# A change to a kernel

A Trainium2 kernel in Tile. Each change is traced through the code before it is run; then its result is given, and at the end why.

## The inputs

From the reference program:

~~~python
D_MODEL = 2048
BATCH = 1
SEQ = 256
DEPTH = 2
N_A_LAYERS = DEPTH // 2
N_B_LAYERS = DEPTH - N_A_LAYERS
SSD_EXPAND = 2
SSD_D_INNER = SSD_EXPAND * D_MODEL
SSD_HEAD_DIM = 64
SSD_N_HEADS = SSD_D_INNER // SSD_HEAD_DIM
SSD_N_GROUPS = 8
SSD_HEADS_PER_GROUP = SSD_N_HEADS // SSD_N_GROUPS
SSD_D_STATE = 128
SSD_CONV_W = 4
SSD_CHUNK = 256
SSD_BC_DIM = SSD_N_GROUPS * SSD_D_STATE
SSD_CONV_DIM = SSD_D_INNER + 2 * SSD_BC_DIM
SSD_IN_DIM = SSD_D_INNER + SSD_CONV_DIM + SSD_N_HEADS
DIL_PATTERNS = ((128, 1), (512, 4), (2048, 16))
DIL_N_GROUPS = len(DIL_PATTERNS)
DIL_HEADS = 8
DIL_HEAD_DIM = 128
DIL_Q_WIDTH = DIL_N_GROUPS * DIL_HEADS * DIL_HEAD_DIM
DIL_OUT_WIDTH = DIL_HEADS * DIL_HEAD_DIM
DIL_IN_DIM = DIL_Q_WIDTH + DIL_OUT_WIDTH
DIL_KV_DIM = 2 * DIL_Q_WIDTH
DIL_BLOCK = 128
DEEPNORM_ALPHA = (2 * DEPTH) ** 0.25
DEEPNORM_BETA = (8 * DEPTH) ** -0.25
LN_EPS = 1e-5
RMS_EPS = 1e-5
kernel_name = "hybrid_yoco_ssd_dilated_alibi_deepnorm"
def setup_inputs(seed: int = 0) -> dict:
    key = jax.random.key(seed)
    ks = jax.random.split(key, 20)
    f32 = jnp.float32
    nA, nB, D = N_A_LAYERS, N_B_LAYERS, D_MODEL
    nrm = lambda k, shp, sc: jax.random.normal(k, shp, f32) * sc
    dt0 = jnp.exp(jax.random.uniform(ks[8], (nA, SSD_N_HEADS), f32,
                                     np.log(1e-3), np.log(1e-1)))
    return {
        "x": nrm(ks[0], (BATCH, SEQ, D), 1.0),
        "c": nrm(ks[1], (BATCH, D), 1.0),
        "ada_w": nrm(ks[2], (DEPTH, D, 3 * D), 0.1 * D ** -0.5),
        "ada_b": nrm(ks[3], (DEPTH, 3 * D), 0.01),
        "ln_g": 1.0 + nrm(ks[4], (DEPTH, D), 0.01),
        "ln_b": nrm(ks[5], (DEPTH, D), 0.01),
        "a_in_w": nrm(ks[6], (nA, D, SSD_IN_DIM), D ** -0.5),
        "a_conv_w": nrm(ks[7], (nA, SSD_CONV_W, SSD_CONV_DIM), SSD_CONV_W ** -0.5),
        "a_conv_b": nrm(ks[9], (nA, SSD_CONV_DIM), 0.01),
        "a_dt_bias": dt0 + jnp.log(-jnp.expm1(-dt0)),
        "a_A_log": jnp.log(jax.random.uniform(ks[10], (nA, SSD_N_HEADS), f32, 1.0, 16.0)),
        "a_D": 1.0 + nrm(ks[11], (nA, SSD_N_HEADS), 0.01),
        "a_norm_g": 1.0 + nrm(ks[12], (nA, SSD_D_INNER), 0.01),
        "a_out_w": nrm(ks[13], (nA, SSD_D_INNER, D), DEEPNORM_BETA * SSD_D_INNER ** -0.5),
        "kv_w": nrm(ks[14], (D, DIL_KV_DIM), D ** -0.5),
        "b_in_w": nrm(ks[15], (nB, D, DIL_IN_DIM), D ** -0.5),
        "b_out_w": nrm(ks[16], (nB, DIL_OUT_WIDTH, D), DEEPNORM_BETA * DIL_OUT_WIDTH ** -0.5),
    }
def setup_inputs(seed=0):
    import zlib
    import numpy as np
    out = dict(_drawn_inputs(seed))
    spreads = {}
    factors = {'ada_b': 6.572, 'ln_g': 4.032, 'ln_b': 3.886, 'a_conv_b': 8.0, 'a_D': 8.0, 'a_norm_g': 8.0}
    for name, (base, spread) in spreads.items():
        noise = np.random.default_rng([zlib.crc32(name.encode()), seed]).standard_normal(out[name].shape)
        drawn = base * np.exp(spread * noise) if base else spread * noise
        out[name] = __import__('jax').numpy.asarray(drawn.astype(out[name].dtype))
    for name, factor in factors.items():
        out[name] = (out[name] * factor).astype(out[name].dtype)
    return out
~~~

## The kernel

This version passes the check below. Lines that stand in the diff are not repeated here, as marked.

~~~python
from contextlib import ExitStack
import numpy as np
import concourse.bass as bass
import concourse.tile as tile
from concourse import mybir
from concourse._compat import with_exitstack
F32 = mybir.dt.float32
F32R = mybir.dt.float32r
I32 = mybir.dt.int32
AF = mybir.ActivationFunctionType
ALU = mybir.AluOpType
AX = mybir.AxisListType
PSUM = bass.MemoryType.PSUM
DRAM = bass.MemoryType.DRAM
P = 128
L = 256
D = 2048
KT = D // P
DI = 4096
G = 8
HPG = 8
NH = 64
H = 8
NG = 3
ALPHA = 4.0 ** 0.25
EPS = 1e-5
# ... lines 27 to 43 stand in the diff
    wp = ctx.enter_context(tc.tile_pool(name="wp", bufs=3))
    act = ctx.enter_context(tc.tile_pool(name="act", bufs=2))
# ... lines 46 to 52 stand in the diff
    nc.sync.dma_start(cc, cst)
    def pv(name):
        a, b = OFF[name]
        return prm[:, a:b]
# ... lines 57 to 68 stand in the diff
        hi = wp.tile([P, 1024], F32R, name="whi")
        S.activation(hi, raw, AF.Copy)
# ... lines 71 to 91 stand in the diff
            for k in range(2):
                kt = 2 * q + k
                for b in range(2):
                    h_, l_ = ahi(kt)[:, b * P:b * P + P], alo(kt)[:, b * P:b * P + P]
# ... lines 96 to 101 stand in the diff
        V.tensor_tensor(dst_lo, val, dst_hi.bitcast(F32), op=ALU.subtract)
    magic = cons.tile([P, 2], I32, name="magic")
    V.memset(magic, 0x5F3759DF)
    def rsqrt(v, tag):
        y = sm.tile([P, 2], F32, name=tag + "y")
        sh = sm.tile([P, 2], I32, name=tag + "s")
        V.tensor_scalar(sh, v.bitcast(I32), 1, None, op0=ALU.logical_shift_right)
        V.tensor_tensor(y.bitcast(I32), magic, sh, op=ALU.subtract)
        t = sm.tile([P, 2], F32, name=tag + "t")
        for _ in range(4):
            V.tensor_tensor(t, y, y, op=ALU.mult)
# ... lines 113 to 161 stand in the diff
        pa = cA.enter_context(tc.tile_pool(name="pa", bufs=1))
# ... lines 163 to 191 stand in the diff
            V.scalar_tensor_tensor(e, vv, -1.0, vv, op0=ALU.mult, op1=ALU.max)
            S.activation(e, e, AF.Exp, scale=-1.0)
            s_ = pe.tile([64, L], F32, name="s_", bufs=1)
            V.tensor_scalar(s_, e, 2.0, None, op0=ALU.add)
            V.reciprocal(s_, s_)
            V.tensor_tensor(s_, s_, e, op=ALU.mult)
            V.tensor_tensor(e, s_, s_, op=ALU.mult)
            q_ = pe.tile([64, L], F32, name="q_", bufs=1)
            V.tensor_scalar(q_, e, 2.0 / 17, 2.0 / 15, op0=ALU.mult, op1=ALU.add)
            for n in (13, 11, 9, 7, 5, 3, 1):
                V.tensor_tensor(q_, q_, e, op=ALU.mult)
                V.tensor_scalar(q_, q_, 2.0 / n, None, op0=ALU.add)
            V.tensor_tensor(q_, q_, s_, op=ALU.mult)
            dtc = pe.tile([64, L], F32, name="dtc", bufs=1)
            V.scalar_tensor_tensor(dtc, vv, 0.0, q_, op0=ALU.max, op1=ALU.add)
            ea = pe.tile([64, 1], F32, name="ea", bufs=1)
            S.activation(ea, pv("alog")[:64], AF.Exp)
            ac = pe.tile([64, L], F32, name="ac", bufs=1)
            V.tensor_scalar(ac, dtc, ea, -1.0, op0=ALU.mult, op1=ALU.mult)
            aT = pe.tile([P, 2, NH], F32, name="aT", bufs=1)
            for src, dst in ((dtc, dtT), (ac, aT)):
                pt = aux.tile([P, 512], F32, name="aux")[:, :128].rearrange("p (b h) -> p b h", b=2)
                for b in range(2):
                    T.transpose(pt[:, b, :], src[:, b * P:b * P + P], ident[:64, :64])
                V.tensor_copy(dst, pt)
            pc = aux.tile([P, 512], F32, name="aux")[:, :128].rearrange("p (b h) -> p b h", b=2)
            T.matmul(pc[:, 0, :], tri, aT[:, 0, :], start=True, stop=True)
# ... lines 219 to 232 stand in the diff
                S.activation(acc, ps, AF.Identity, bias=pv("convb")[:, ct:ct + 1], scale=w[:, 3:4])
                for j in (2, 1, 0):
                    o = 3 - j
# ... lines 236 to 253 stand in the diff
                T.matmul(pcb[:, 256:384], bm[:, P:L], cm_[:, P:L], start=True, stop=True)
                cb = px.tile([P, 384], F32, name="cb")
                V.tensor_tensor(cb, pcb, cbmask, op=ALU.mult)
                segs = []
                for w in range(2):
                    h0 = g * HPG + 4 * w
                    cbc = px.tile([P, 4, L], F32, name="cbc")
                    nc.sync.dma_start(cbc, bass.AP(tensor=cumd.tensor, offset=cumd.offset + h0 * L,
                                                   ap=[[0, P], [L, 4], [1, L]]))
# ... lines 263 to 302 stand in the diff
                        T.matmul(pss[:, b:b + 1], sq[:, i, b * P:b * P + P], ones[:, 0:1],
# ... lines 304 to 335 stand in the diff
            for b in range(2):
                V.bn_aggr(mv[:, b, :], st[b])
            ve = sm.tile([P, 2], F32, name="ve", bufs=1)
            V.tensor_scalar(ve, mv[:, :, 1], EPS, None, op0=ALU.add)
            r = rsqrt(ve, "l")
            nb = sm.tile([P, 2], F32, name="nb", bufs=1)
            V.scalar_tensor_tensor(nb, mv[:, :, 0], -1.0, r, op0=ALU.mult, op1=ALU.mult)
# ... lines 343 to 414 stand in the diff
                nm = sm.tile([P, 1], F32, name="nm")
                V.tensor_reduce(nm, sc, axis=AX.XY, op=ALU.max, negate=True)
                den = sm.tile([P, 1], F32, name="den")
                S.activation(sc, sc, AF.Exp, bias=nm, accum_out=den)
# ... lines 419 to 425 stand in the diff
                    if g == 1:
# ... lines 427 to 454 stand in the diff
            cs_ = slice(512 * c, 512 * c + 512)
            S.activation(u[b][:, cs_], u[b][:, cs_], AF.Identity, bias=nb[:, b:b + 1], scale=r[:, b:b + 1])
            V.tensor_tensor(u[b][:, cs_], u[b][:, cs_], lnt[:, 0, cs_], op=ALU.mult)
            V.tensor_tensor(u[b][:, cs_], u[b][:, cs_], lnt[:, 1, cs_], op=ALU.add)
            nc.sync.dma_start(out[b * P:b * P + P, cs_], u[b][:, cs_])
def _cm(v):
    return v.reshape(-1, P).T
def _pieces(w, ncol=512, k=2):
    K_, N_ = w.shape
    a = w.reshape(K_ // (P * k), k, P, N_ // ncol, ncol)
    return np.ascontiguousarray(a.transpose(3, 0, 2, 1, 4)).reshape(N_ // ncol, K_ // (P * k), P, k * ncol)
def _dt(w):
    a = np.zeros((2, 8, P, P), w.dtype)
    a[..., :64] = w.reshape(2, 8, P, 64)
    return a.transpose(0, 2, 1, 3).reshape(2, P, 1024)
def _layout(x, c, ada_w, ada_b, ln_g, ln_b, a_in_w, a_conv_w, a_conv_b, a_dt_bias,
            a_A_log, a_D, a_norm_g, a_out_w, kv_w, b_in_w, b_out_w):
    f = np.float32
# ... lines 473 to 480 stand in the diff
    put("dsk", _cm(np.repeat(a_D[0], 64)))
    put("dtb", a_dt_bias[0][:, None])
    put("alog", a_A_log[0][:, None])
    put("lng", _cm(ln_g[0]))
    put("lnb", _cm(ln_b[0]))
    cst = np.zeros((P, NCONST), f)
    i = np.arange(P)
    cst[:, CI:CI + 128] = np.eye(P)
# ... lines 489 to 510 stand in the diff
def kernel(**inputs):
    import concourse.bacc as _bacc
    import concourse.tile as _tile
    from concourse import mybir as _mybir
    from concourse.bass_utils import run_bass_kernel_spmd as _run
    laid = _layout(**{k: np.asarray(v) for k, v in inputs.items()})
    nc = _bacc.Bacc("TRN2", target_bir_lowering=False, num_devices=1)
    arrays, args = {}, {}
    for name, a in laid.items():
        a = np.ascontiguousarray(a)
        arrays[f"in_{name}"] = a
        args[name] = nc.dram_tensor(f"in_{name}", a.shape, _mybir.dt.from_np(a.dtype), kind="ExternalInput").ap()
    out = nc.dram_tensor("out", (L, D), _mybir.dt.float32, kind="ExternalOutput").ap()
    with _tile.TileContext(nc) as tc:
        trunk(tc, out=out, **args)
    r = _run(nc, [arrays], core_ids=[0])
    return np.asarray(r.results[0]["out"]).reshape(1, L, D)
~~~

## The check

Each version is built for the chip and then run in the instruction-level simulator with its race detector on. The run must end, and the outputs must be finite and agree with the reference within bounds. A version can fail by a data race, a semaphore race, a deadlock, NaN or inf, wrong values, a read of memory that it has not written, or a refusal by the build. The simulator fills memory that was never written with NaN and refuses most reads of bytes that still belong to an earlier tile. Tile gives a tile its slot at its first write; tiles of one tag take their slots in the order in which the code first writes them, while other ready work may be reordered; a deadlock over slots is found when the kernel is built.

## Change 1, to the kernel above

~~~diff
--- before.py
+++ after.py
@@ -27,17 +27,17 @@
 SCALE = 128.0 ** -0.5
 NEG = -1.0e30
 SLOPES = [2.0 ** (-8.0 * n / 24.0) for n in range(1, 25)]
-_SIZES = [("c", 16), ("adab", 2 * 2 * 16), ("convw", 48 * 4), ("convb", 48), ("normg", 32),
+_SIZES = [("adab", 2 * 3 * 16), ("convw", 48 * 4), ("convb", 48), ("normg", 32),
           ("dsk", 32), ("dtb", 1), ("alog", 1), ("lng", 16), ("lnb", 16)]
 OFF, _o = {}, 0
 for _n, _s in _SIZES:
     OFF[_n] = (_o, _o + _s)
     _o += _s
 NPAR = _o
-CI, CT, CM, CD, CA = 0, 128, 256, 640, 896
-NCONST = 896 + 768
+CI, CT, CM, NCONST = 0, 128, 256, 640
+CD, CA, NBIAS = 0, 256, 256 + 768
 @with_exitstack
-def trunk(ctx, tc, xT, x, par, cst, gateb_row, lnrow, ada, wdt, win, wout, wkv, wbin, wbout, out):
+def trunk(ctx, tc, xT, x, c, par, cst, bias, lnrow, ada, wdt, win, wout, wkv, wbin, wbout, out):
     nc = tc.nc
     V, S, T, PO = nc.vector, nc.scalar, nc.tensor, nc.gpsimd
     cons = ctx.enter_context(tc.tile_pool(name="cons", bufs=1))
@@ -46,7 +46,13 @@
     sm = ctx.enter_context(tc.tile_pool(name="sm", bufs=2))
     dr = ctx.enter_context(tc.tile_pool(name="dr", bufs=2, space=DRAM))
     mm = ctx.enter_context(tc.tile_pool(name="mm", bufs=4, space=PSUM))
-    aux = ctx.enter_context(tc.tile_pool(name="aux", bufs=4, space=PSUM))
+    aux = ctx.enter_context(tc.tile_pool(name="aux", bufs=2, space=PSUM))
+    def bcast(dst, src, off=0):
+        nc.sync.dma_start(dst, bass.AP(tensor=src.tensor, offset=src.offset + off,
+                                       ap=[[0, P], [1, dst.shape[-1]]]))
+    cb_ = cons.tile([P, D], F32, name="cb_")
+    bcast(cb_, c)
+    S.activation(cb_, cb_, AF.Silu)
     prm = cons.tile([P, NPAR], F32, name="prm")
     nc.sync.dma_start(prm, par)
     cc = cons.tile([P, NCONST], F32, name="cc")
@@ -57,12 +63,10 @@
     ident = cc[:, CI:CI + 128]
     tri = cc[:, CT:CT + 128]
     cbmask = cc[:, CM:CM + 384]
-    dmat = cc[:, CD:CD + 256]
-    amask = cc[:, CA:CA + 768].rearrange("p (g k) -> p g k", g=3)
     ones = cons.tile([P, P], F32, name="ones")
     V.memset(ones, 1.0)
     def load_piece(src):
-        raw = wp.tile([P, 1024], F32, name="raw", bufs=5)
+        raw = wp.tile([P, 1024], F32, name="raw", bufs=6)
         nc.sync.dma_start(raw, src)
         return raw
     def split(raw):
@@ -71,21 +75,38 @@
         lo = wp.tile([P, 1024], F32R, name="wlo")
         V.tensor_tensor(lo, raw, hi.bitcast(F32), op=ALU.subtract)
         return hi.rearrange("p (k n) -> p k n", k=2), lo.rearrange("p (k n) -> p k n", k=2)
-    def cm_quad(src, ahi, alo, nk=KT):
-        ps = [mm.tile([P, 2, L], F32, name="acc") for _ in range(2)]
-        for q in range(nk // 2):
-            hi, lo = split(load_piece(src[q]))
-            for k in range(2):
-                kt = 2 * q + k
-                for n in range(4):
-                    o = ps[n // 2][:, n % 2, :]
-                    c = slice(n * P, n * P + P)
-                    first = kt == 0 and n % 2 == 0
-                    T.matmul(o, hi[:, k, c], ahi[:, kt, :], start=first, stop=False, skip_group_check=True)
-                    T.matmul(o, hi[:, k, c], alo[:, kt, :], start=False, stop=False, skip_group_check=True)
-                    T.matmul(o, lo[:, k, c], ahi[:, kt, :], start=False, stop=kt == nk - 1, skip_group_check=True)
+    jobs = []
+    def background(n, every=1):
+        state[0] += n
+        while state[0] >= every and jobs:
+            state[0] -= every
+            jobs.pop(0)()
+    state = [0]
+    def cm_quads(work, ahi, alo, pre=None, rate=(0, 1)):
+        for q in range(KT // 2):
+            if pre:
+                pre(q)
+            for src, ps in work:
+                hi, lo = split(load_piece(src[q]))
+                for k in range(2):
+                    kt = 2 * q + k
+                    for n in range(4):
+                        o = ps[n // 2][:, n % 2, :]
+                        c_ = slice(n * P, n * P + P)
+                        first = kt == 0 and n % 2 == 0
+                        T.matmul(o, hi[:, k, c_], ahi[:, kt, :], start=first, stop=False, skip_group_check=True)
+                        T.matmul(o, hi[:, k, c_], alo[:, kt, :], start=False, stop=False, skip_group_check=True)
+                        T.matmul(o, lo[:, k, c_], ahi[:, kt, :], start=False, stop=kt == KT - 1, skip_group_check=True)
+                background(*rate)
+    def acc_pair(pool=None):
+        return [(pool or mm).tile([P, 2, L], F32, name="acc") for _ in range(2)]
+    def cm_quad(src, ahi, alo, rate=(0, 1)):
+        ps = acc_pair()
+        cm_quads([(src, ps)], ahi, alo, rate=rate)
+        return ps
+    def tiles(ps):
         return [ps[n // 2][:, n % 2, :] for n in range(4)]
-    def tm_chunk(src, ahi, alo, nk=KT):
+    def tm_chunk(src, ahi, alo, nk=KT, rate=(0, 1)):
         ps = [mm.tile([P, 512], F32, name="acc") for _ in range(2)]
         for q in range(nk // 2):
             hi, lo = split(load_piece(src[q]))
@@ -96,6 +117,7 @@
                     T.matmul(ps[b], h_, hi[:, k, :], start=kt == 0, stop=False)
                     T.matmul(ps[b], h_, lo[:, k, :], start=False, stop=False)
                     T.matmul(ps[b], l_, hi[:, k, :], start=False, stop=kt == nk - 1)
+            background(*rate)
         return ps
     def split_act(dst_hi, dst_lo, val, hi_engine=None):
         S.activation(dst_hi, val, AF.Copy)
@@ -113,49 +135,37 @@
             V.scalar_tensor_tensor(t, t, -0.5, v, op0=ALU.mult, op1=ALU.mult)
             V.scalar_tensor_tensor(y, t, 1.5, y, op0=ALU.add, op1=ALU.mult)
         return y
-    cs = cons.tile([P, KT], F32, name="cs")
-    S.activation(cs, pv("c"), AF.Silu)
-    cpad = cons.tile([P, KT, 32], F32, name="cpad")
-    V.memset(cpad, 0.0)
-    V.tensor_copy(cpad[:, :, 0], cs)
-    sc1 = [cons.tile([P, KT], F32, name=f"sc1_{i}") for i in range(2)]
-    sft = [cons.tile([P, KT], F32, name=f"sft_{i}") for i in range(2)]
+    KIND = ("shift", "scale", "gate")
+    mod = [{k: cons.tile([P, KT], F32, name=f"{k}{i}") for k in KIND} for i in range(2)]
+    gated = [dr.tile([D], F32, name=f"gated{i}", bufs=1) for i in range(2)]
     for i in range(2):
-        a = OFF["adab"][0] + 32 * i
-        V.tensor_copy(sft[i], prm[:, a:a + 16])
-        V.tensor_scalar(sc1[i], prm[:, a + 16:a + 32], 1.0, None, op0=ALU.add)
-    gated = [dr.tile([D], F32, name=f"gated_{i}", bufs=1) for i in range(2)]
-    def ada_block(layer, b):
-        ps = aux.tile([P, 512], F32, name="aux")[:, :256]
-        for kt in range(KT):
-            raw = load_piece(ada[layer, b, kt])
-            for j in range(4):
-                T.matmul(ps[32 * j:32 * j + 32, :], cpad[:, kt, :], raw[:, 256 * j:256 * j + 256],
-                         start=kt == 0, stop=kt == KT - 1)
-        row = sm.tile([P, 256], F32, name="row", bufs=1)
-        V.tensor_copy(row, ps)
-        if b < 4:
-            pt = aux.tile([P, 512], F32, name="aux")[:, :256].rearrange("p (a n) -> p a n", a=2)
-            for a in range(2):
-                T.transpose(pt[:, a, :], row[:, a * P:a * P + P], ident)
-            for dst, j0 in ((sc1[layer], 0), (sft[layer], 64)):
-                d = dst[:, 4 * b:4 * b + 4].rearrange("p (j a) -> p a j", a=2)
-                V.tensor_tensor(d, pt[:, :, j0:j0 + 64:32], d, op=ALU.add)
-        else:
-            for j in range(4):
-                n = (b - 4) * 1024 + 256 * j
-                nc.sync.dma_start(gated[layer][n:n + 256][None, :], row[32 * j:32 * j + 1, :])
-    def bcast(dst, src, off=0):
-        nc.sync.dma_start(dst, bass.AP(tensor=src.tensor, offset=src.offset + off,
-                                       ap=[[0, P], [1, dst.shape[-1]]]))
-    def gate_bcast(layer, t):
-        bcast(t, gated[layer])
-        for n in range(4):
-            gb = sm.tile([P, 512], F32, name="xr")
-            bcast(gb, gateb_row, layer * D + 512 * n)
-            c = slice(512 * n, 512 * n + 512)
-            V.scalar_tensor_tensor(t[:, c], t[:, c], 1.0, gb, op0=ALU.add, op1=ALU.add)
-        return t
+        o = OFF["adab"][0] + 48 * i
+        V.tensor_scalar(prm[:, o + 16:o + 48], prm[:, o + 16:o + 48], 1.0, None, op0=ALU.add)
+    def ada_half(layer, kind, ct, half):
+        raw = load_piece(ada[layer, KIND.index(kind), ct, half])
+        d = mod[layer][kind][:, ct:ct + 1]
+        part = sm.tile([P, 1], F32, name="part", bufs=4)
+        V.scalar_tensor_tensor(raw, raw, 1.0, cb_[:, 1024 * half:1024 * half + 1024], op0=ALU.mult, op1=ALU.mult,
+                               accum_out=part if half else d)
+        if half:
+            o = OFF["adab"][0] + 48 * layer + 16 * KIND.index(kind) + ct
+            V.scalar_tensor_tensor(d, part, prm[:, o:o + 1], d, op0=ALU.add, op1=ALU.add)
+    def gate_out(layer):
+        pt = aux.tile([P, 512], F32, name="aux")[:KT, :P]
+        T.transpose(pt, mod[layer]["gate"], ident)
+        row = sm.tile([KT, P], F32, name="row", bufs=1)
+        V.tensor_copy(row, pt)
+        nc.sync.dma_start(gated[layer].rearrange("(k p) -> k p", p=P), row)
+    def queue(layer, kinds):
+        for ct in range(KT):
+            for kind in kinds:
+                for half in range(2):
+                    jobs.append(lambda kind=kind, ct=ct, half=half: ada_half(layer, kind, ct, half))
+        if "gate" in kinds:
+            jobs.append(lambda: gate_out(layer))
+    def drain():
+        while jobs:
+            jobs.pop(0)()
     hhi = act.tile([P, KT, L], F32R, name="actT")
     hlo = act.tile([P, KT, L], F32R, name="actT")
     with ExitStack() as cA:
@@ -163,29 +173,44 @@
         y = [pa.tile([P, 4, L], F32, name=f"y{g}") for g in range(G)]
         dtT = pa.tile([P, 2, NH], F32, name="dtT")
         cumT = pa.tile([P, 2, NH], F32, name="cumT")
+        ncumT = pa.tile([P, 2, NH], F32, name="ncumT")
         cumd = dr.tile([64, L], F32, name="cumd", bufs=1)
         with ExitStack() as cS:
-            pe = cS.enter_context(tc.tile_pool(name="pe", bufs=2))
-            for b in range(4):
-                ada_block(0, b)
-                xb = pe.tile([P, 4, L], F32, name="xt")
-                nc.sync.dma_start(xb, xT[:, 4 * b:4 * b + 4, :])
-                for k in range(4):
-                    kt = 4 * b + k
-                    t = pe.tile([P, L], F32, name="htmp")
-                    V.tensor_scalar(t, xb[:, k, :], sc1[0][:, kt:kt + 1], sft[0][:, kt:kt + 1],
-                                    op0=ALU.mult, op1=ALU.add)
-                    split_act(hhi[:, kt, :], hlo[:, kt, :], t)
-            pd = mm.tile([P, 512], F32, name="acc")[:, :L]
-            for q in range(2):
-                hi, lo = split(load_piece(wdt[q]))
-                hi, lo = (t.rearrange("p k n -> p (k n)").rearrange("p (k n) -> p k n", n=P) for t in (hi, lo))
-                for k in range(8):
-                    kt = 8 * q + k
-                    T.matmul(pd, hi[:, k, :], hhi[:, kt, :], start=kt == 0, stop=False)
-                    T.matmul(pd, hi[:, k, :], hlo[:, kt, :], start=False, stop=False)
-                    T.matmul(pd, lo[:, k, :], hhi[:, kt, :], start=False, stop=kt == KT - 1)
+            px = cS.enter_context(tc.tile_pool(name="px", bufs=2))
+            first = [acc_pair(), acc_pair()]
+            sz0 = px.tile([P, 4, L], F32, name="sz")
+            pd = aux.tile([P, 512], F32, name="aux")[:, :L]
+            with ExitStack() as c0:
+                pe = c0.enter_context(tc.tile_pool(name="pe", bufs=2))
+                ex = c0.enter_context(tc.tile_pool(name="ex", bufs=2, space=PSUM))
+                first.append(acc_pair(ex))
+                xb = {}
+                def h_tiles(q):
+                    if q % 2 == 0:
+                        xb[0] = pe.tile([P, 4, L], F32, name="xt")
+                        nc.sync.dma_start(xb[0], xT[:, 2 * q:2 * q + 4, :])
+                    for kt in (2 * q, 2 * q + 1):
+                        for kind in ("scale", "shift"):
+                            for half in range(2):
+                                ada_half(0, kind, kt, half)
+                        t = pe.tile([P, L], F32, name="htmp")
+                        V.tensor_scalar(t, xb[0][:, kt % 4, :], mod[0]["scale"][:, kt:kt + 1],
+                                        mod[0]["shift"][:, kt:kt + 1], op0=ALU.mult, op1=ALU.add)
+                        split_act(hhi[:, kt, :], hlo[:, kt, :], t)
+                    if q % 4 == 3:
+                        hi, lo = split(load_piece(wdt[q // 4]))
+                        hi, lo = (t.rearrange("p k n -> p (k n)").rearrange("p (k n) -> p k n", n=P) for t in (hi, lo))
+                        for k in range(8):
+                            kt = 2 * q - 6 + k
+                            T.matmul(pd, hi[:, k, :], hhi[:, kt, :], start=kt == 0, stop=False)
+                            T.matmul(pd, hi[:, k, :], hlo[:, kt, :], start=False, stop=False)
+                            T.matmul(pd, lo[:, k, :], hhi[:, kt, :], start=False, stop=kt == KT - 1)
+                cm_quads(list(zip((win[0], win[4], win[12]), first)), hhi, hlo, pre=h_tiles)
+                for w in range(2):
+                    S.activation(sz0[:, 2 * w:2 * w + 2, :], first[2][w], AF.Silu)
             pd = pd[:64]
+            aux2 = cS.enter_context(tc.tile_pool(name="aux2", bufs=2, space=PSUM))
+            pe = px
             vv = pe.tile([64, L], F32, name="vv", bufs=1)
             V.tensor_scalar(vv, pd, pv("dtb")[:64], None, op0=ALU.add)
             e = pe.tile([64, L], F32, name="e", bufs=1)
@@ -219,14 +244,13 @@
             T.matmul(pc[:, 1, :], ones, aT[:, 0, :], start=True, stop=False)
             T.matmul(pc[:, 1, :], tri, aT[:, 1, :], start=False, stop=True)
             V.tensor_copy(cumT, pc)
+            V.tensor_scalar(ncumT, pc, -1.0, None, op0=ALU.mult)
             pr = aux.tile([P, 512], F32, name="aux")[:64, :L]
             for b in range(2):
                 T.transpose(pr[:, b * P:b * P + P], cumT[:, b, :], ident)
             cumr = pe.tile([64, L], F32, name="cumr", bufs=1)
             V.tensor_copy(cumr, pr)
             nc.sync.dma_start(cumd, cumr)
-        with ExitStack() as cS:
-            px = cS.enter_context(tc.tile_pool(name="px", bufs=2))
             def conv(ps, ct, dst):
                 w = pv("convw")[:, 4 * ct:4 * ct + 4]
                 acc = px.tile([P, L], F32, name="cacc", bufs=3)
@@ -236,18 +260,22 @@
                     V.scalar_tensor_tensor(acc[:, o:], ps[:, :L - o], w[:, j:j + 1], acc[:, o:],
                                            op0=ALU.mult, op1=ALU.add)
                 S.activation(dst, acc, AF.Silu)
-            bc = {}
-            for g in range(G):
-                if g % 2 == 0:
-                    ps = cm_quad(win[g // 2], hhi, hlo)
-                    for i in range(2):
-                        bc[g + i] = px.tile([P, 2, L], F32, name="bcm", bufs=3)
-                        conv(ps[2 * i], 32 + g + i, bc[g + i][:, 0, :])
-                        conv(ps[2 * i + 1], 40 + g + i, bc[g + i][:, 1, :])
-                ps = cm_quad(win[4 + g], hhi, hlo)
-                xs = px.tile([P, 4, L], F32, name="xs")
+            xs, bc, sz = {}, {}, {0: sz0}
+            R = (2, 5)
+            def bc_conv(g, ps):
+                for i in range(2):
+                    bc[g + i] = px.tile([P, 2, L], F32, name="bcm", bufs=3)
+                    conv(tiles(ps)[2 * i], 32 + g + i, bc[g + i][:, 0, :])
+                    conv(tiles(ps)[2 * i + 1], 40 + g + i, bc[g + i][:, 1, :])
+            def xs_conv(g, ps):
+                xs[g] = px.tile([P, 4, L], F32, name="xs")
                 for i in range(4):
-                    conv(ps[i], 4 * g + i, xs[:, i, :])
+                    conv(tiles(ps)[i], 4 * g + i, xs[g][:, i, :])
+            def z_gate(g, ps):
+                sz[g] = px.tile([P, 4, L], F32, name="sz")
+                for w in range(2):
+                    S.activation(sz[g][:, 2 * w:2 * w + 2, :], ps[w], AF.Silu)
+            def stage1(g):
                 pcb = aux.tile([P, 512], F32, name="aux")[:, :384]
                 bm, cm_ = bc[g][:, 0, :], bc[g][:, 1, :]
                 T.matmul(pcb[:, 0:256], bm[:, 0:P], cm_, start=True, stop=True)
@@ -263,40 +291,40 @@
                     seg = px.tile([P, 4, 384], F32, name="seg")
                     for hh in range(4):
                         hd = h0 + hh
-                        V.tensor_scalar(seg[:, hh, 0:256], cbc[:, hh, :], cumT[:, 0, hd:hd + 1], 0.0,
-                                        op0=ALU.subtract, op1=ALU.min)
-                        V.tensor_scalar(seg[:, hh, 256:384], cbc[:, hh, P:L], cumT[:, 1, hd:hd + 1], 0.0,
-                                        op0=ALU.subtract, op1=ALU.min)
-                    S.activation(seg, seg, AF.Exp)
-                    V.tensor_tensor(seg, seg, cb[:, None, :].to_broadcast([P, 4, 384]), op=ALU.mult)
+                        S.activation(seg[:, hh, 0:256], cbc[:, hh, :], AF.Exp, bias=ncumT[:, 0, hd:hd + 1])
+                        S.activation(seg[:, hh, 256:384], cbc[:, hh, P:L], AF.Exp, bias=ncumT[:, 1, hd:hd + 1])
+                    V.scalar_tensor_tensor(seg, seg, 1.0, cb[:, None, :].to_broadcast([P, 4, 384]),
+                                           op0=ALU.min, op1=ALU.mult)
                     segs.append(seg)
                 xd = px.tile([P, 2, 512], F32, name="xd", bufs=1)
                 for b in range(2):
                     px_ = aux.tile([P, 512], F32, name="aux")
                     for i in range(4):
-                        T.transpose(px_[:, i * P:i * P + P], xs[:, i, b * P:b * P + P], ident)
+                        T.transpose(px_[:, i * P:i * P + P], xs[g][:, i, b * P:b * P + P], ident)
                     V.tensor_tensor(xd[:, b, :].rearrange("p (h e) -> p h e", h=HPG),
                                     px_.rearrange("p (h e) -> p h e", h=HPG),
                                     dtT[:, b, g * HPG:(g + 1) * HPG, None].to_broadcast([P, HPG, 64]),
                                     op=ALU.mult)
-                pz = cm_quad(win[12 + g], hhi, hlo)
+                return segs, xd
+            def stage2(g, segs, xd):
                 ys = y[g]
-                sq = px.tile([P, 4, L], F32, name="sq", bufs=1)
                 for i in range(4):
-                    py = aux.tile([P, 512], F32, name="aux")[:, :L]
+                    if i % 2 == 0:
+                        pys = aux2.tile([P, 2, L], F32, name="py")
+                    py = pys[:, i % 2, :]
                     for s in range(2):
                         hh = 2 * i + s
                         o = py[64 * s:64 * s + 64, :]
                         e_ = slice(64 * hh, 64 * hh + 64)
-                        T.matmul(o, xd[:, 0, e_], segs[hh // 4][:, hh % 4, 0:256], start=True, stop=False)
-                        T.matmul(o[:, P:L], xd[:, 1, e_], segs[hh // 4][:, hh % 4, 256:384], start=False, stop=True)
+                        seg = segs[hh // 4][:, hh % 4, :]
+                        T.matmul(o, xd[:, 0, e_], seg[:, 0:256], start=True, stop=False)
+                        T.matmul(o[:, P:L], xd[:, 1, e_], seg[:, 256:384], start=False, stop=True)
                     ct = 4 * g + i
-                    sz = px.tile([P, L], F32, name="sz")
-                    S.activation(sz, pz[i], AF.Silu)
-                    V.scalar_tensor_tensor(ys[:, i, :], xs[:, i, :], pv("dsk")[:, ct:ct + 1], py,
+                    V.scalar_tensor_tensor(ys[:, i, :], xs[g][:, i, :], pv("dsk")[:, ct:ct + 1], py,
                                            op0=ALU.mult, op1=ALU.add)
-                    V.tensor_tensor(ys[:, i, :], ys[:, i, :], sz, op=ALU.mult)
-                    S.activation(sq[:, i, :], ys[:, i, :], AF.Square)
+                V.tensor_tensor(ys, ys, sz[g], op=ALU.mult)
+                sq = px.tile([P, 4, L], F32, name="sq", bufs=1)
+                S.activation(sq, ys, AF.Square)
                 pss = aux.tile([P, 512], F32, name="aux")[:, :2]
                 for b in range(2):
                     for i in range(4):
@@ -304,32 +332,45 @@
                                  start=i == 0, stop=i == 3)
                 ms = sm.tile([P, 2], F32, name="ms")
                 V.tensor_scalar(ms, pss, 1.0 / 512, EPS, op0=ALU.mult, op1=ALU.add)
-                rs = rsqrt(ms, "a")
+                return rsqrt(ms, "a")
+            def stage3(g, rs):
                 prs = aux.tile([P, 512], F32, name="aux")[:, :L]
                 for b in range(2):
                     T.matmul(prs[:, b * P:b * P + P], rs[:, b:b + 1].to_broadcast([P, P]), ident,
                              start=True, stop=True)
                 for i in range(4):
                     ct = 4 * g + i
-                    V.scalar_tensor_tensor(ys[:, i, :], ys[:, i, :], pv("normg")[:, ct:ct + 1], prs,
+                    V.scalar_tensor_tensor(y[g][:, i, :], y[g][:, i, :], pv("normg")[:, ct:ct + 1], prs,
                                            op0=ALU.mult, op1=ALU.mult)
-                if g < 2:
-                    ada_block(0, 4 + g)
-                else:
-                    ada_block(1, g - 2)
+            queue(0, ("gate",))
+            queue(1, ("scale", "shift"))
+            bc_conv(0, first[0])
+            xs_conv(0, first[1])
+            rs = None
+            for g in range(G):
+                if g % 2 == 1 and g < G - 1:
+                    bc_conv(g + 1, cm_quad(win[(g + 1) // 2], hhi, hlo, rate=R))
+                if g < G - 1:
+                    xs_conv(g + 1, cm_quad(win[5 + g], hhi, hlo, rate=R))
+                if rs is not None:
+                    stage3(g - 1, rs)
+                st1 = stage1(g)
+                if g < G - 1:
+                    z_gate(g + 1, cm_quad(win[13 + g], hhi, hlo, rate=R))
+                rs = stage2(g, *st1)
+            stage3(G - 1, rs)
         pn = cA.enter_context(tc.tile_pool(name="pn", bufs=1))
-        gate = gate_bcast(0, pn.tile([P, D], F32, name="gate"))
         yhi = [act.tile([P, KT, L], F32R, name="actT") for _ in range(2)]
         ylo = [pn.tile([P, 4, L], F32R, name=f"ylo{g}") for g in range(G)]
         for g in range(G):
             split_act(yhi[g // 4][:, 4 * (g % 4):4 * (g % 4) + 4, :], ylo[g], y[g])
-        u = [act.tile([P, D], F32, name=f"u{b}", bufs=1) for b in range(2)]
+        pu = ctx.enter_context(tc.tile_pool(name="pu", bufs=1, side="right"))
+        u = [pu.tile([P, D], F32, name=f"u{b}") for b in range(2)]
         st = [sm.tile([P, 4, 6], F32, name=f"st{b}", bufs=1) for b in range(2)]
         def residual(n, ps, b, gate_, xres):
             c = slice(512 * n, 512 * n + 512)
-            t = sm.tile([P, 512], F32, name="rt")
-            V.tensor_tensor(t, ps, gate_[:, c], op=ALU.mult)
-            V.scalar_tensor_tensor(u[b][:, c], xres, ALPHA, t, op0=ALU.mult, op1=ALU.add)
+            V.tensor_tensor(gate_[1], ps, gate_[0], op=ALU.mult)
+            V.scalar_tensor_tensor(u[b][:, c], xres, ALPHA, gate_[1], op0=ALU.mult, op1=ALU.add)
             V.bn_stats(st[b][:, n, :], u[b][:, c])
         def ln_scale():
             mv = sm.tile([P, 2, 2], F32, name="mv", bufs=1)
@@ -343,72 +384,101 @@
             return r, nb
         for n in range(4):
             ps = tm_chunk(wout[n], lambda kt: yhi[kt // 16][:, kt % 16, :], lambda kt: ylo[kt // 4][:, kt % 4, :],
-                          nk=2 * KT)
-            for b in range(2):
-                xr = sm.tile([P, 512], F32, name="xr")
+                          nk=2 * KT, rate=(3, 4))
+            gt = pn.tile([P, 512], F32, name="gt", bufs=2)
+            bcast(gt, gated[0], 512 * n)
+            for b in range(2):
+                xr = pn.tile([P, 512], F32, name="xr", bufs=2)
                 nc.sync.dma_start(xr, x[b * P:b * P + P, 512 * n:512 * n + 512])
-                residual(n, ps[b], b, gate, xr)
+                residual(n, ps[b], b, (gt, pn.tile([P, 512], F32, name="rt", bufs=2)), xr)
+        drain()
         r, nb = ln_scale()
         for c in range(4):
             for b in range(2):
                 cs_ = slice(512 * c, 512 * c + 512)
-                S.activation(u[b][:, cs_], u[b][:, cs_], AF.Identity, bias=nb[:, b:b + 1], scale=r[:, b:b + 1])
+                if b == 0:
+                    S.activation(u[b][:, cs_], u[b][:, cs_], AF.Identity, bias=nb[:, b:b + 1], scale=r[:, b:b + 1])
+                else:
+                    V.tensor_scalar(u[b][:, cs_], u[b][:, cs_], r[:, b:b + 1], nb[:, b:b + 1],
+                                    op0=ALU.mult, op1=ALU.add)
     ph = ctx.enter_context(tc.tile_pool(name="ph", bufs=1))
     xhi, xlo = (act.tile([P, KT, L], F32R, name="actT") for _ in range(2))
     h1hi, h1lo = (ph.tile([P, KT, L], F32R, name=n) for n in ("h1hi", "h1lo"))
-    with ExitStack() as cL:
-        pl = cL.enter_context(tc.tile_pool(name="pl", bufs=3))
-        for kt in range(KT):
+    pb = ctx.enter_context(tc.tile_pool(name="pb", bufs=1))
+    hx, lx = (lambda kt: xhi[:, kt, :]), (lambda kt: xlo[:, kt, :])
+    queue(1, ("gate",))
+    def x_tiles(q):
+        for kt in (2 * q, 2 * q + 1):
             pt = aux.tile([P, 512], F32, name="aux")[:, :L]
             for b in range(2):
                 T.transpose(pt[:, b * P:b * P + P], u[b][:, kt * P:kt * P + P], ident)
             t = pl.tile([P, L], F32, name="xtmp")
             S.activation(t, pt, AF.Identity, bias=pv("lnb")[:, kt:kt + 1], scale=pv("lng")[:, kt:kt + 1])
-            V.tensor_copy(xhi[:, kt, :], t)
-            V.tensor_tensor(xlo[:, kt, :], t, xhi[:, kt, :].bitcast(F32), op=ALU.subtract)
-            t2 = pl.tile([P, L], F32, name="htmp")
-            V.tensor_scalar(t2, t, sc1[1][:, kt:kt + 1], sft[1][:, kt:kt + 1], op0=ALU.mult, op1=ALU.add)
-            S.activation(h1hi[:, kt, :], t2, AF.Copy)
-            V.tensor_tensor(h1lo[:, kt, :], t2, h1hi[:, kt, :].bitcast(F32), op=ALU.subtract)
-        lnr = [pl.tile([P, D], F32, name="lnr", bufs=2) for _ in range(2)]
-        for i in range(2):
-            bcast(lnr[i], lnrow, i * D)
-        for b in range(2):
-            PO.tensor_tensor(u[b], u[b], lnr[0], op=ALU.mult)
-            PO.tensor_tensor(u[b], u[b], lnr[1], op=ALU.add)
-    pb = ctx.enter_context(tc.tile_pool(name="pb", bufs=2))
-    hx, lx = (lambda kt: xhi[:, kt, :]), (lambda kt: xlo[:, kt, :])
+            split_act(xhi[:, kt, :], xlo[:, kt, :], t)
+    kk0 = pb.tile([P, 12, L], F32, name="kk").rearrange("p (g i) l -> p g i l", g=NG)
+    with ExitStack() as cL:
+        pl = cL.enter_context(tc.tile_pool(name="pl", bufs=3))
+        ex = cL.enter_context(tc.tile_pool(name="ex1", bufs=2, space=PSUM))
+        ps = [acc_pair(), acc_pair(), acc_pair(ex)]
+        cm_quads([(wkv[2 * g], ps[g]) for g in range(NG)], xhi, xlo, pre=x_tiles)
+        for g in range(NG):
+            for w in range(2):
+                S.activation(kk0[:, g, 2 * w:2 * w + 2, :], ps[g][w], AF.Copy)
+        for kt in range(KT):
+            t = pl.tile([P, L], F32, name="htmp")
+            S.activation(t, xhi[:, kt, :].bitcast(F32), AF.Identity, bias=mod[1]["shift"][:, kt:kt + 1],
+                         scale=mod[1]["scale"][:, kt:kt + 1])
+            V.scalar_tensor_tensor(t, xlo[:, kt, :].bitcast(F32), mod[1]["scale"][:, kt:kt + 1], t,
+                                   op0=ALU.mult, op1=ALU.add)
+            split_act(h1hi[:, kt, :], h1lo[:, kt, :], t)
+        for n in range(4):
+            cs_ = slice(512 * n, 512 * n + 512)
+            lnr = [pl.tile([P, 512], F32, name=f"lnr{i}", bufs=2) for i in range(2)]
+            for i in range(2):
+                bcast(lnr[i], lnrow, i * D + 512 * n)
+            for b in range(2):
+                PO.tensor_tensor(u[b][:, cs_], u[b][:, cs_], lnr[0], op=ALU.mult)
+                PO.tensor_tensor(u[b][:, cs_], u[b][:, cs_], lnr[1], op=ALU.add)
+    pc2 = ctx.enter_context(tc.tile_pool(name="pc2", bufs=2))
+    aux2 = ctx.enter_context(tc.tile_pool(name="aux3", bufs=2, space=PSUM))
+    bs = pc2.tile([P, NBIAS], F32, name="bs", bufs=1)
+    nc.sync.dma_start(bs, bias)
+    dmat = bs[:, CD:CD + 256]
+    amask = bs[:, CA:CA + 768].rearrange("p (g k) -> p g k", g=3)
     ots = []
+    R = (1, 3)
     for hq in range(2):
-        kk = pb.tile([P, 12, L], F32, name="kk", bufs=1).rearrange("p (g i) l -> p g i l", g=NG)
-        qq = pb.tile([P, 12, L], F32, name="qq", bufs=1).rearrange("p (g i) l -> p g i l", g=NG)
-        vt = pb.tile([P, NG, 2, 512], F32, name="vt", bufs=1)
-        ot = pb.tile([P, 4, L], F32, name="ot")
+        if hq == 0:
+            kk = kk0
+        else:
+            kk = pb.tile([P, 12, L], F32, name="kk").rearrange("p (g i) l -> p g i l", g=NG)
+        qq = pc2.tile([P, 12, L], F32, name="qq", bufs=1).rearrange("p (g i) l -> p g i l", g=NG)
+        vt = pc2.tile([P, NG, 2, 512], F32, name="vt", bufs=1)
+        ot = pc2.tile([P, 4, L], F32, name="ot")
         ots.append(ot)
+        if hq == 1:
+            for g in range(NG):
+                ps = cm_quad(wkv[2 * g + hq], xhi, xlo, rate=R)
+                for w in range(2):
+                    S.activation(kk[:, g, 2 * w:2 * w + 2, :], ps[w], AF.Copy)
         for g in range(NG):
-            ps = cm_quad(wkv[2 * g + hq], xhi, xlo)
-            for i in range(4):
-                S.activation(kk[:, g, i, :], ps[i], AF.Copy)
-            ps = cm_quad(wbin[2 * g + hq], h1hi, h1lo)
-            for i in range(4):
-                S.activation(qq[:, g, i, :], ps[i], AF.Copy)
+            ps = tm_chunk(wkv[6 + 2 * g + hq], hx, lx, rate=R)
+            for b in range(2):
+                S.activation(vt[:, g, b, :], ps[b], AF.Copy)
         for g in range(NG):
-            ps = tm_chunk(wkv[6 + 2 * g + hq], hx, lx)
-            for b in range(2):
-                S.activation(vt[:, g, b, :], ps[b], AF.Copy)
-        if hq == 0:
-            ada_block(1, 4)
-            ada_block(1, 5)
+            ps = cm_quad(wbin[2 * g + hq], h1hi, h1lo, rate=R)
+            for w in range(2):
+                S.activation(qq[:, g, 2 * w:2 * w + 2, :], ps[w], AF.Copy)
         for i in range(4):
             h = 4 * hq + i
-            pT = pb.tile([P, NG, 384], F32, name="pT", bufs=2)
+            pT = pc2.tile([P, NG, 384], F32, name="pT", bufs=1)
             for b in range(2):
                 n = P * (b + 1)
-                sc = pb.tile([P, NG, n], F32, name=f"sc{b}", bufs=1)
+                sc = pc2.tile([P, NG, n], F32, name=f"sc{b}", bufs=1)
                 for g in range(NG):
                     pq = aux.tile([P, 512], F32, name="aux")[:, :n]
                     T.matmul(pq, qq[:, g, i, b * P:b * P + P], kk[:, g, i, :n], start=True, stop=True)
-                    bi = pb.tile([P, 256], F32, name="bi", bufs=2)[:, :n]
+                    bi = pc2.tile([P, 256], F32, name="bi", bufs=2)[:, :n]
                     V.scalar_tensor_tensor(bi, dmat[:, 256 - n:], SLOPES[g * H + h], amask[:, g, 256 - n:],
                                            op0=ALU.mult, op1=ALU.add)
                     V.scalar_tensor_tensor(sc[:, g, :], pq, SCALE, bi, op0=ALU.mult, op1=ALU.add)
@@ -419,7 +489,7 @@
                 V.reciprocal(den, den)
                 V.tensor_scalar(sc, sc, den, None, op0=ALU.mult)
                 for g in range(NG):
-                    pp = aux.tile([P, 512], F32, name="aux")[:, :n]
+                    pp = aux2.tile([P, 512], F32, name="po")[:, :n]
                     for kb in range(b + 1):
                         T.transpose(pp[:, kb * P:kb * P + P], sc[:, g, kb * P:kb * P + P], ident)
                     d = pT[:, g, 0:P] if b == 0 else pT[:, g, P:384]
@@ -427,28 +497,31 @@
                         V.tensor_copy(d, pp)
                     else:
                         S.activation(d, pp, AF.Copy)
-            po = aux.tile([P, 512], F32, name="aux")[:, :L]
+            po = aux2.tile([P, 512], F32, name="po")[:, :L]
             for g in range(NG):
                 T.matmul(po, vt[:, g, 0, i * P:i * P + P], pT[:, g, 0:256], start=g == 0, stop=False)
                 T.matmul(po[:, P:L], vt[:, g, 1, i * P:i * P + P], pT[:, g, 256:384], start=False, stop=g == NG - 1)
             V.tensor_copy(ot[:, i, :], po)
-        pz = cm_quad(wbin[6 + hq], h1hi, h1lo)
-        for i in range(4):
-            sz = pb.tile([P, L], F32, name="sz")
-            S.activation(sz, pz[i], AF.Silu)
-            V.tensor_tensor(ot[:, i, :], ot[:, i, :], sz, op=ALU.mult)
-    oghi, oglo = (pb.tile([P, 12, L], F32R, name=n, bufs=1) for n in ("kk", "qq"))
+        pz = cm_quad(wbin[6 + hq], h1hi, h1lo, rate=R)
+        sz = pc2.tile([P, 4, L], F32, name="sz", bufs=1)
+        for w in range(2):
+            S.activation(sz[:, 2 * w:2 * w + 2, :], pz[w], AF.Silu)
+        V.tensor_tensor(ot, ot, sz, op=ALU.mult)
+    drain()
+    oghi = pb.tile([P, 12, L], F32R, name="kk")
+    oglo = pc2.tile([P, 12, L], F32R, name="qq", bufs=1)
     for hq in range(2):
         c = slice(4 * hq, 4 * hq + 4)
         split_act(oghi[:, c, :], oglo[:, c, :], ots[hq])
-    gate1 = gate_bcast(1, act.tile([P, D], F32, name="actT"))
+    gt = act.tile([P, 2, D], F32, name="actT")
+    bcast(gt[:, 0, :], gated[1])
     lnt = act.tile([P, 2, D], F32, name="actT")
     for i in range(2):
         bcast(lnt[:, i, :], lnrow, (2 + i) * D)
     for n in range(4):
         ps = tm_chunk(wbout[n], lambda kt: oghi[:, kt, :], lambda kt: oglo[:, kt, :], nk=H)
         for b in range(2):
-            residual(n, ps[b], b, gate1, u[b][:, 512 * n:512 * n + 512])
+            residual(n, ps[b], b, (gt[:, 0, 512 * n:512 * n + 512], gt[:, 1, 512 * (n % 4):512 * (n % 4) + 512]), u[b][:, 512 * n:512 * n + 512])
     r, nb = ln_scale()
     for c in range(4):
         for b in range(2):
@@ -473,8 +546,8 @@
     par = np.zeros((P, NPAR), f)
     def put(name, a):
         par[:a.shape[0], OFF[name][0]:OFF[name][1]] = a
-    put("c", _cm(c[0]))
-    put("adab", np.concatenate([_cm(ada_b[i, j * D:(j + 1) * D]) for i in range(2) for j in range(2)], 1))
+    ab = ada_b.reshape(2, 3, KT, P)
+    put("adab", ab.transpose(3, 0, 1, 2).reshape(P, 96))
     put("convw", a_conv_w[0].T.reshape(48, P, 4).transpose(1, 0, 2).reshape(P, 192))
     put("convb", _cm(a_conv_b[0]))
     put("normg", _cm(a_norm_g[0]))
@@ -489,22 +562,20 @@
     up = (i[:, None] <= i[None, :]).astype(f)
     cst[:, CT:CT + 128] = up
     cst[:, CM:CM + 384] = np.concatenate([up, np.ones((P, P), f), up], 1)
+    bias = np.zeros((P, NBIAS), f)
     delta = 128 + i[:, None] - np.arange(256)[None, :]
-    cst[:, CD:CD + 256] = -delta
+    bias[:, CD:CD + 256] = -delta
     for g, (win_, dil) in enumerate(((128, 1), (512, 4), (2048, 16))):
         ok = (delta >= 0) & (delta % dil == 0) & (delta <= win_)
-        cst[:, CA + 256 * g:CA + 256 * g + 256] = np.where(ok, 0.0, NEG)
-    a = ada_w.reshape(2, KT, P, 3, 4, 512)
-    ss = a[:, :, :, [1, 0]].transpose(0, 4, 1, 2, 3, 5).reshape(2, 4, KT, P, 1024)
-    gg = a[:, :, :, 2].reshape(2, KT, P, 2, 1024).transpose(0, 3, 1, 2, 4)
-    ada = np.concatenate([ss, gg], 1)
+        bias[:, CA + 256 * g:CA + 256 * g + 256] = np.where(ok, 0.0, NEG)
+    ada = ada_w.reshape(2, 2, 1024, 3, KT, P).transpose(0, 3, 4, 1, 5, 2)
     w = a_in_w[0]
     z, xs, bb, cc, dt = (w[:, a:b] for a, b in ((0, 4096), (4096, 8192), (8192, 9216), (9216, 10240), (10240, 10304)))
     bc = np.stack([bb.reshape(D, G, P), cc.reshape(D, G, P)], 2).reshape(D, 2048)
     win = _pieces(np.concatenate([bc, xs, z], 1))
     return {
-        "xT": x[0].T.reshape(KT, P, L).transpose(1, 0, 2), "x": x[0], "par": par, "cst": cst,
-        "gateb_row": ada_b[:, 2 * D:], "lnrow": np.stack([ln_g[0], ln_b[0], ln_g[1], ln_b[1]]),
+        "xT": x[0].T.reshape(KT, P, L).transpose(1, 0, 2), "x": x[0], "c": c, "par": par, "cst": cst, "bias": bias,
+        "lnrow": np.stack([ln_g[0], ln_b[0], ln_g[1], ln_b[1]]),
         "ada": ada, "wdt": _dt(dt), "win": win,
         "wout": _pieces(a_out_w[0]), "wkv": _pieces(kv_w), "wbin": _pieces(b_in_w[0]), "wbout": _pieces(b_out_w[0]),
     }
~~~

### Trace

1. The hunks, in order.
- Constants: `c` leaves `par`, `adab` grows to 96 columns, `dmat` and `amask` move to a new input `bias`.
- Pools: `aux` goes from 4 to 2 banks; new `cb_` [128,2048] holds Silu of `c`; `raw` goes to 6 slots.
- `cm_quad` becomes `cm_quads` with several accumulator pairs; `jobs` and `background` are new.
- `ada_block` is replaced by `ada_half` on VectorE with `accum_out`, plus `gate_out` and DRAM `gated`.
- Start of layer 0: three pairs at once, PSUM pool `ex`, `pd` in `aux`, `px` opened early, `aux2`, `ncumT`.
- The SSD loop is split into `stage1` to `stage3`; in `stage1` the clamp moves from before `Exp` to after it.
- `u` moves to pool `pu` with `side="right"`; `residual` takes a scratch tile.
- Layer 1: `x_tiles`, `kk0`, `ex1`, `pc2`, `aux3`, `bs`; `h1` is rebuilt from `xhi` and `xlo`.
- `_layout`: new `adab`, `ada`, `bias`.

2. PSUM banks. `mm` 4 + `aux` 2 + `ex` 2 = 8; a [128,2,256] fp32 tile is 2 KiB, one bank. `ex` closes before `aux2` opens, `aux2` closes with `cS`, `ex1` closes before `aux3`. The peak is 8 of 8.

3. Is there a slot cycle? `pd` holds one `aux` slot from q=3 until `vv` reads it; the jobs are not queued yet, so nothing else asks for `aux`. `first[0]` and `first[1]` hold all 4 `mm` slots until `bc_conv(0)` and `xs_conv(0)`, which precede the next `cm_quad`.
- `xs` (2 slots): `xs[g+1]` is written in trip g and takes the slot of `xs[g-1]`, last read in `stage2(g-1)`.
- `sz` (2 slots): `sz[2]` is written in trip 1 after `stage2(0)` has read `sz0`.
- `bcm` (3 slots): trip 1 writes `bc[2]` into the free slot and `bc[3]` into that of `bc[0]`, read in `stage1(0)`. Trip 3 writes `bc[4]` and `bc[5]` over `bc[1]` and `bc[2]`, with `bc[3]` still live. That is three live tiles.
- `rs` ("ay", 2 slots) is read in the next trip, before `stage2` makes a new one.
- `actT` (2 slots): `gt` and `lnt` follow `xhi` and `xlo`, last read by the hq=1 `tm_chunk`.
No wait points forward in program order.

4. The modulation values. `ada_w.reshape(2,2,1024,3,KT,P).transpose(0,3,4,1,5,2)` gives [layer, kind, ct, half, p, j], matching `ada[layer, kind, ct, half]` against `cb_[:, 1024*half:]`. Half 0 writes `d` through `accum_out`; half 1 forms `(part + bias) + d`. The +1 goes on columns 16 to 48 of each layer, scale and gate, as the removed code did with `sc1` and `gate_bcast`. The old layout `[1, 0]` put index 1 into `sc1`, which agrees with `KIND`. That `accum_out` of this instruction is a sum along the free dimension is the builder's definition; the Trainium skill does not say.

5. Do jobs run before their results are read? The queue holds 32 + 1 + 64 = 97 jobs. The loop has 3 + 7 + 7 = 17 `cm_quad` calls of 8 steps at rate (2,5): 272/5 = 54 jobs. `gate_out(0)` is job 33, so it is traced before `bcast(gt, gated[0], ...)`. `drain()` finishes the layer 1 scale and shift before the `htmp` loop, and the second `drain()` puts `gate_out(1)` before `bcast(gt[:, 0, :], gated[1])`. Each read has its writer ahead of it.

6. The `dt` matmuls: q=3 gives kt 0 to 7, q=7 gives kt 8 to 15, each after `split_act` has written those `hhi` columns. `xb[0][:, kt % 4, :]` for q=2 loads columns 4 to 7 and reads kt 4, 5 at 0, 1. The indices agree.

7. The decay matrix. Before: `min(cbc - cumT, 0)`, then `Exp`, so every value lay in [0,1]. After:
`S.activation(seg[:, hh, 0:256], cbc[:, hh, :], AF.Exp, bias=ncumT[:, 0, hd:hd + 1])`
The exponent is cum[l] − cum[s], s the partition and l the column. `ac = dtc * ea * -1` is negative, so cum falls with position, and for l < s the exponent is positive: the sum of dt·A over up to 127 positions. Does it pass the fp32 limit of about 88.7?
- A is uniform in [1,16] per head; dt0 is log-uniform in [0.001,0.1].
- dt = softplus(z + bias) with z of about unit spread, since `a_in_w` has scale D^-0.5 and h has spread near 1. For small values the mean is about dt0·e^0.5, roughly 1.5·dt0.
- Overflow needs 127·1.5·dt0·A > 88.7, so dt0·A > 0.47. A head with dt0 = 0.06 and A = 10 has exponent about 114.
- The share of such heads is the mean over A of ln(0.1·A/0.47)/ln(100) where positive: 0 below A = 4.7, 0.16 at 10, 0.27 at 16, about 0.12 overall.
- Over 64 heads about 8 are expected; the chance of none is 0.88^64, under 0.1 %.
So `seg` receives +inf in the below-diagonal corner for several heads, in both the `0:256` and `256:384` parts.

8. Does the next line remove it? `V.scalar_tensor_tensor(seg, seg, 1.0, cb..., op0=ALU.min, op1=ALU.mult)` gives min(inf, 1) = 1, times `cb`, which `cbmask` (`up`, 1 where s <= l) has set to 0 there. The product is 0, so the final values would be right. The inf still exists as the written output of the `Exp` and as the read input of the `min`. The Trainium skill, "ScalarE: Activation LUTs", states that the engine handles inputs outside the table range in its profile stage, without giving the exact result for a finite exp overflow; fp32 arithmetic gives inf. The check counts NaN or inf on the way, and the removed clamp was the only printed line that kept this value finite.

9. Remaining places. `h1 = xhi*scale + shift + xlo*scale` equals the old expression. The GpSimd updates of `u` follow the transposes in `x_tiles` and touch SBUF only. `pys[:, 1, :]` starts a new group after the group of i=0 has ended, so the cleared bits cost nothing. `gt[:, 1, ...]` is written by `residual` before it is read. In `first[...]` banks only n even starts at kt=0, and n odd overwrites on cleared bits.

10. SBUF, layer 0, per partition in KiB: `cb_` 8, `prm` and `cc` 4.2, `wp` 24 + 12 + 12, `act` 32, `pa` 33.5, `px` about 8 (`sz`) + 8 (`xs`) + 6 + 3 + 3 + 8 + 12 + 4 + 4 + 6.5 = 62.5, `pe` 10. That is about 199, more than 5 below the roughly 208 that the Trainium skill, "SBUF — State Buffer", gives as usable. Layer 1: 61 + 32 + `pu` 16 + `ph` 32 + `pb` 12 + `pc2` about 51 = 204. In bytes: `cons` 8192 + 1736 + 2560 + 512 + 416 = 13416, `wp` 49152, `act` 32768, `pu` 16384, `ph` 32768, `pb` 12288, `pc2` 4096 + 12288 + 12288 + 8192 + 4608 + 1536 + 3072 + 2048 + 4096 = 52224, `sm` about 1300. The total is about 210300, below about 212800. It fits narrowly; the placement of `side="right"` is not printed.

11. Weighing. Banks, slots, job order and layouts close. Space fits by about 2.5 KiB, leaving a smaller risk of refusal. The fault that the printed lines and the input ranges produce on every schedule is the unclamped `Exp` in `stage1`, which overflows to inf in `seg` in one of the early groups. The version would pass only if an inf that is later clamped is tolerated. The forecast is a failure by inf on the way.

Verdict before the run: it produces NaN or inf (chance of passing: 27 in 100).

### Result

The version produced NaN or inf.

~~~text
NonfiniteError: dt.float32@cbc_1667_set+512:[[1024, 128], [1, 256]]_acted has 47 nonfinite elements, 0.1434326171875%
~~~

## Trying a fix

Step 7 found this fault: the 47 nonfinite elements, 0.1434 % of a 128 by 256 output, belong to the `Exp` of `cbc` into `seg[:, hh, 0:256]`. A repair must clamp the exponent at 0 before both `Exp` parts, since the later `ALU.min` comes too late.

~~~diff
--- before.py
+++ after.py
@@ -292,6 +292,9 @@
                     for hh in range(4):
                         hd = h0 + hh
-                        S.activation(seg[:, hh, 0:256], cbc[:, hh, :], AF.Exp, bias=ncumT[:, 0, hd:hd + 1])
-                        S.activation(seg[:, hh, 256:384], cbc[:, hh, P:L], AF.Exp, bias=ncumT[:, 1, hd:hd + 1])
+                        V.tensor_scalar(seg[:, hh, 0:256], cbc[:, hh, :], ncumT[:, 0, hd:hd + 1], 0.0,
+                                        op0=ALU.add, op1=ALU.min)
+                        V.tensor_scalar(seg[:, hh, 256:384], cbc[:, hh, P:L], ncumT[:, 1, hd:hd + 1], 0.0,
+                                        op0=ALU.add, op1=ALU.min)
+                    S.activation(seg, seg, AF.Exp)
                     V.scalar_tensor_tensor(seg, seg, 1.0, cb[:, None, :].to_broadcast([P, 4, 384]),
                                            op0=ALU.min, op1=ALU.mult)
~~~

Every exponent is at most 0 when `Exp` reads it, so `seg` stays within [0,1] in all groups, and on or above the diagonal the values do not change. No tile, slot or byte is added, and `seg` is fully written before the one `Exp`. The run stopped in the SSD loop, so a fault in later groups or layer 1 could still show; the traced indices and job order make that the smaller risk. Chance of passing: 86 in 100.

The patched version passed the check.

The run confirms that clamping before `Exp` cures the overflow (the patched version was not run on a chip). Since the kept `ALU.min` and the masked zeros already bring each overflowed element to 0, the patch likely changes no output on a chip: it removes the inf that the simulator refuses and so quiets the check. It gives up the direct biased `Exp` in `stage1`: two VectorE instructions per head return, and `ALU.min` with 1.0 stays, now redundant. The cause's "must clamp the exponent at 0" is too strong: with that `ALU.min` kept, any bound on the exponent from 0 to safely below about 88.7 also serves. The `256:384` half was not tested alone.

## Why change 1 failed

The deciding rule comes from the message: the simulator refuses a nonfinite activation result where it is produced, so a later `ALU.min` and a masked zero cannot excuse it. Before the change, `op1=ALU.min` with 0.0 stood ahead of `Exp` and kept every exponent at or below 0.

On a chip the code shows min(inf, 1) times a masked 0 giving 0, so likely only the checker objects (not run).

The trace in hindsight. The forecast was right. Step 7 found the overflow and step 8 tied it to the check on values on the way.

Step 10, "about 199": its listed terms give 8 + 4.2 + 48 + 32 + 33.5 + 62.5 + 10 = 198.2. The terms `bcm` 6, `cacc` 3, `cb` 3, `cbc` 8 and `seg` 12 are right, but the last term of `px`, 6.5, is too low: `vv`, `e`, `s_`, `q_`, `dtc`, `ac` and `cumr` take 1 KiB each and `aT` takes 0.5, which makes 7.5, so `px` is 63.5 and the sum 199.2. The list also leaves out `ones`, `mod`, `magic` and `sm`, about 2 KiB more. About 201 is still more than 5 below 208, so the finding stands.

Step 4 rested on an unprinted definition of `accum_out`, step 10 on the unprinted `side="right"`. The build succeeded, which settles space. The patched version keeps both and passed, which settles them in the simulator only. The trace named no second fault, and none showed once the first was gone.

To carry over. When a change moves a clamp from before `Exp` to after it, bound the exponent over the masked elements too, using the input ranges; past about 88.7 the fp32 result is inf before any mask applies.
